# Passing the second layer's normalized activations through DRAM as one fp32 tensor and splitting them into high and low parts inside the second input projection

A Trainium2 kernel in raw Bass, reviewed for correctness before it was run.

## The reference

~~~python
import math
import jax, jax.numpy as jnp
from jax import lax
import numpy as np
D_MODEL = 1024
BATCH = 1
SEQ = 2048
DEPTH = 2
CHUNK = 64
Q_BLOCK = 128
ROPE_THETA = 10000.0
EPS = 1e-6
DIFF_HEADS = 4
DIFF_HEAD_DIM = 64
DIFF_V_DIM = 2 * DIFF_HEAD_DIM
DIFF_QK = DIFF_HEADS * 2 * DIFF_HEAD_DIM
DIFF_WIDTH = DIFF_HEADS * DIFF_V_DIM
POOL_WINDOWS = (2, 4, 8, 16)
POOL_GROUPS = len(POOL_WINDOWS)
POOL_WIDTH = D_MODEL // 2
POOL_GROUP_DIM = POOL_WIDTH // POOL_GROUPS
AB_WIDTH = DIFF_WIDTH + POOL_WIDTH
AB_IN = 2 * DIFF_QK + DIFF_WIDTH + POOL_WIDTH + AB_WIDTH
SWA_HEADS = 16
SWA_KV_HEADS = 2
SWA_GROUP = SWA_HEADS // SWA_KV_HEADS
SWA_HEAD_DIM = 64
SWA_WIDTH = SWA_HEADS * SWA_HEAD_DIM
SWA_KV = SWA_KV_HEADS * SWA_HEAD_DIM
SWA_WINDOW = 128
WINDOW_CHUNKS = SWA_WINDOW // CHUNK
C_IN = SWA_WIDTH + 2 * SWA_KV + SWA_WIDTH
N_EVEN = (DEPTH + 1) // 2
N_ODD = DEPTH // 2
kernel_name = "hybrid_diffattn_pool_swa_sandwich"
def rmsnorm(x, g):
    xf = x.astype(jnp.float32)
    y = xf * lax.rsqrt(jnp.mean(xf * xf, axis=-1, keepdims=True) + EPS)
    return (y * g.astype(jnp.float32)).astype(x.dtype)
def rope_tables(length, dim):
    inv_freq = ROPE_THETA ** (-jnp.arange(0, dim, 2, dtype=jnp.float32) / dim)
    pos = jnp.arange(length, dtype=jnp.float32)
    ang = pos[:, None] * inv_freq[None, :]
    ang = jnp.concatenate([ang, ang], axis=-1)
    return jnp.cos(ang), jnp.sin(ang)
def apply_rope(x, cos, sin):
    extra = x.ndim - 3
    c = cos.reshape(cos.shape[0], *([1] * extra), cos.shape[1])
    s = sin.reshape(sin.shape[0], *([1] * extra), sin.shape[1])
    xf = x.astype(jnp.float32)
    x1, x2 = jnp.split(xf, 2, axis=-1)
    rot = jnp.concatenate([-x2, x1], axis=-1)
    return (xf * c + rot * s).astype(x.dtype)
def diff_attention(q, k, v, lam):
    B, L, H, _, Dh = q.shape
    nb = L // Q_BLOCK
    scale = Dh ** -0.5
    qb = jnp.moveaxis(q.reshape(B, nb, Q_BLOCK, H, 2, Dh), 1, 0)
    key_chunk = jnp.arange(L) // CHUNK
    def block(args):
        qi, i = args
        s = jnp.einsum('bqhcd,bkhcd->bhcqk', qi, k).astype(jnp.float32) * scale
        q_chunk = (i * Q_BLOCK + jnp.arange(Q_BLOCK)) // CHUNK
        mask = key_chunk[None, :] <= q_chunk[:, None]
        s = jnp.where(mask[None, None, None], s, -jnp.inf)
        p = jax.nn.softmax(s, axis=-1)
        a = p[:, :, 0] - lam * p[:, :, 1]
        return jnp.einsum('bhqk,bkhd->bqhd', a.astype(v.dtype), v)
    o = lax.map(block, (qb, jnp.arange(nb)))
    return jnp.moveaxis(o, 0, 1).reshape(B, L, H, v.shape[-1])
def multiscale_pool(u, w, scale):
    B, L, _ = u.shape
    ug = u.reshape(B, L, POOL_GROUPS, POOL_GROUP_DIM)
    outs = []
    for g, win in enumerate(POOL_WINDOWS):
        xg = ug[:, :, g].astype(jnp.float32)
        csum = jnp.cumsum(xg, axis=1)
        lag = jnp.pad(csum[:, :L - win], ((0, 0), (win, 0), (0, 0)))
        count = jnp.minimum(jnp.arange(1, L + 1), win).astype(jnp.float32)
        outs.append((csum - lag) / count[None, :, None] - xg)
    d = jnp.stack(outs, axis=2).astype(u.dtype)
    y = jnp.einsum('blgc,gcd->blgd', d, w)
    return y.reshape(B, L, POOL_WIDTH) * scale
def banded(t, nc):
    B = t.shape[0]
    tc = t.reshape(B, nc, CHUNK, t.shape[2], t.shape[3])
    tp = jnp.pad(tc, ((0, 0), (WINDOW_CHUNKS - 1, 0), (0, 0), (0, 0), (0, 0)))
    return jnp.concatenate([tp[:, j:j + nc] for j in range(WINDOW_CHUNKS)], axis=2)
def swa_sinks(q, k, v, sinks):
    B, L, H, Dh = q.shape
    nc = L // CHUNK
    qc = q.reshape(B, nc, CHUNK, SWA_KV_HEADS, SWA_GROUP, Dh)
    kb, vb = banded(k, nc), banded(v, nc)
    s = jnp.einsum('bnqhgd,bnkhd->bnhgqk', qc, kb).astype(jnp.float32) * (Dh ** -0.5)
    key_chunk = (jnp.arange(nc)[:, None] - (WINDOW_CHUNKS - 1)
                 + jnp.arange(WINDOW_CHUNKS * CHUNK)[None, :] // CHUNK)
    valid = key_chunk >= 0
    s = jnp.where(valid[None, :, None, None, None, :], s, -jnp.inf)
    sink = sinks.astype(jnp.float32).reshape(SWA_KV_HEADS, SWA_GROUP)[None, None, :, :, None, None]
    m = jnp.maximum(jnp.max(s, axis=-1, keepdims=True), sink)
    p = jnp.exp(s - m)
    p = p / (jnp.sum(p, axis=-1, keepdims=True) + jnp.exp(sink - m))
    o = jnp.einsum('bnhgqk,bnkhd->bnqhgd', p.astype(v.dtype), vb)
    return o.reshape(B, L, H * Dh)
def layer_ab(h, w_in, w_out, lam_p, subln, pool_w, pool_scale, lambda_init, cos, sin):
    B, L, _ = h.shape
    proj = h @ w_in
    q, k, v, u, gate = jnp.split(
        proj, [DIFF_QK, 2 * DIFF_QK, 2 * DIFF_QK + DIFF_WIDTH,
               2 * DIFF_QK + DIFF_WIDTH + POOL_WIDTH], axis=-1)
    q = apply_rope(q.reshape(B, L, DIFF_HEADS, 2, DIFF_HEAD_DIM), cos, sin)
    k = apply_rope(k.reshape(B, L, DIFF_HEADS, 2, DIFF_HEAD_DIM), cos, sin)
    v = v.reshape(B, L, DIFF_HEADS, DIFF_V_DIM)
    lp = lam_p.astype(jnp.float32)
    lam = jnp.exp(jnp.sum(lp[0] * lp[1])) - jnp.exp(jnp.sum(lp[2] * lp[3])) + lambda_init
    a = diff_attention(q, k, v, lam)
    a = (rmsnorm(a, subln) * (1.0 - lambda_init)).reshape(B, L, DIFF_WIDTH)
    b = multiscale_pool(u, pool_w, pool_scale)
    y = jnp.concatenate([a, b], axis=-1) * jax.nn.silu(gate)
    return y @ w_out
def layer_c(h, w_in, w_out, sinks, cos, sin):
    B, L, _ = h.shape
    proj = h @ w_in
    q, k, v, gate = jnp.split(
        proj, [SWA_WIDTH, SWA_WIDTH + SWA_KV, SWA_WIDTH + 2 * SWA_KV], axis=-1)
    q = apply_rope(q.reshape(B, L, SWA_HEADS, SWA_HEAD_DIM), cos, sin)
    k = apply_rope(k.reshape(B, L, SWA_KV_HEADS, SWA_HEAD_DIM), cos, sin)
    v = v.reshape(B, L, SWA_KV_HEADS, SWA_HEAD_DIM)
    o = swa_sinks(q, k, v, sinks)
    return (o * jax.nn.silu(gate)) @ w_out
def setup_inputs(seed: int = 0) -> dict:
    key = jax.random.key(seed)
    ks = jax.random.split(key, 12)
    f32 = jnp.float32
    nrm = lambda k, shape, s: jax.random.normal(k, shape, f32) * s
    return {
        "x": nrm(ks[0], (BATCH, SEQ, D_MODEL), 1.0),
        "norm_pre": 1.0 + nrm(ks[1], (DEPTH, D_MODEL), 0.05),
        "norm_post": 1.0 + nrm(ks[2], (DEPTH, D_MODEL), 0.05),
        "ab_w_in": nrm(ks[3], (N_EVEN, D_MODEL, AB_IN), D_MODEL ** -0.5),
        "ab_w_out": nrm(ks[4], (N_EVEN, AB_WIDTH, D_MODEL), AB_WIDTH ** -0.5),
        "diff_lambda": nrm(ks[5], (N_EVEN, 4, DIFF_HEAD_DIM), 0.1),
        "diff_subln": 1.0 + nrm(ks[6], (N_EVEN, DIFF_V_DIM), 0.05),
        "pool_w": nrm(ks[7], (N_EVEN, POOL_GROUPS, POOL_GROUP_DIM, POOL_GROUP_DIM), POOL_GROUP_DIM ** -0.5),
        "pool_scale": 1.0 + nrm(ks[8], (N_EVEN, POOL_WIDTH), 0.1),
        "c_w_in": nrm(ks[9], (N_ODD, D_MODEL, C_IN), D_MODEL ** -0.5),
        "c_w_out": nrm(ks[10], (N_ODD, SWA_WIDTH, D_MODEL), SWA_WIDTH ** -0.5),
        "c_sinks": nrm(ks[11], (N_ODD, SWA_HEADS), 0.5),
    }
def reference(x, norm_pre, norm_post, ab_w_in, ab_w_out, diff_lambda, diff_subln,
              pool_w, pool_scale, c_w_in, c_w_out, c_sinks):
    cos, sin = rope_tables(x.shape[1], DIFF_HEAD_DIM)
    h = x
    for i in range(DEPTH):
        hn = rmsnorm(h, norm_pre[i])
        j = i // 2
        if i % 2 == 0:
            lambda_init = 0.8 - 0.6 * math.exp(-0.3 * i)
            y = layer_ab(hn, ab_w_in[j], ab_w_out[j], diff_lambda[j], diff_subln[j],
                         pool_w[j], pool_scale[j], lambda_init, cos, sin)
        else:
            y = layer_c(hn, c_w_in[j], c_w_out[j], c_sinks[j], cos, sin)
        h = h + rmsnorm(y, norm_post[i])
    return h
_drawn_inputs = setup_inputs
def setup_inputs(seed=0):
    import zlib
    import numpy as np
    out = dict(_drawn_inputs(seed))
    spreads = {}
    factors = {'c_sinks': 8.0}
    for name, (base, spread) in spreads.items():
        noise = np.random.default_rng([zlib.crc32(name.encode()), seed]).standard_normal(out[name].shape)
        drawn = base * np.exp(spread * noise) if base else spread * noise
        out[name] = __import__('jax').numpy.asarray(drawn.astype(out[name].dtype))
    for name, factor in factors.items():
        out[name] = (out[name] * factor).astype(out[name].dtype)
    return out
~~~

## The kernel before

This version passed the check below.

Parts that the change does not touch are left out, as marked.

~~~python
from contextlib import ExitStack
import numpy as np
import concourse.bass as bass
from concourse import mybir
F32 = mybir.dt.float32
F32R = mybir.dt.float32r
ALU = mybir.AluOpType
ACT = mybir.ActivationFunctionType
AX = mybir.AxisListType
P = 128
SEQ = 2048
DM = 1024
KT = DM // P
TT = SEQ // P
SB = 512
NSB = SEQ // SB
EPS = 1e-6
ROPE_THETA = 10000.0
HEADS0 = 4
HD = 64
QK0, V0, U0 = 512, 512, 512
G0 = {"q": 0, "k": 4, "v": 8, "u": 12, "gate": 16}
G1 = {"q": 0, "k": 8, "v": 9, "gate": 10}
NG0, NG1 = 24, 18
WINDOWS = (2, 4, 8, 16)
LAMBDA_INIT = 0.2
# ... lines 27 to 39 left out
class Core:
    def __init__(self):
        self.spent = []
    def semaphore(self, nc, ctx, name):
        made = ctx.enter_context(nc.semaphore(name))
# ... lines 45 to 55 left out
def phase_constants(nc, c, a):
    with ExitStack() as ctx:
        lam_in = ctx.enter_context(nc.sbuf_tensor("lam_in", [P, 4, HD], F32))
        lam_prod = ctx.enter_context(nc.sbuf_tensor("lam_prod", [P, 2, HD], F32))
        lam_sum = ctx.enter_context(nc.sbuf_tensor("lam_sum", [P, 2], F32))
        lam_exp = ctx.enter_context(nc.sbuf_tensor("lam_exp", [P, 2], F32))
        subln_in = ctx.enter_context(nc.sbuf_tensor("subln_in", [P, 1], F32))
        loaded = c.semaphore(nc, ctx, ("const_loaded"))
        zeroed = c.semaphore(nc, ctx, ("const_zeroed"))
        step = c.semaphore(nc, ctx, ("const_step"))
        exped = c.semaphore(nc, ctx, ("const_exped"))
# ... lines 67 to 91 left out
        def _(dve):
# ... lines 93 to 101 left out
            dve.scalar_tensor_tensor(c.lam[:, 1:2], lam_exp[:, 1:2], LAMBDA_INIT, lam_exp[:, 0:1],
                                     ALU.subtract, ALU.subtract).then_inc(step, 1)
            dve.wait_ge(step, 3)
        @block.scalar
# ... lines 106 to 108 left out
def norm_and_transpose(nc, c, src, gain, hn_hi, hn_lo):
    with ExitStack() as ctx:
        def sb(name, shape, dt=F32):
            return ctx.enter_context(nc.sbuf_tensor(name, shape, dt))
        def sem(name):
            return c.semaphore(nc, ctx, (name))
# ... lines 115 to 145 left out
        def _(act):
# ... lines 147 to 154 left out
            def evacuate(b, i, t):
                act.wait_ge(turned[b], i + 1)
                act.activation(hn_hi[cols(t, 0)], bank(b, 0)[:].rearrange("p (k n) -> p k n", k=4), ACT.Copy)
                act.activation(hn_hi[cols(t, 1)], bank(b, 1)[:].rearrange("p (k n) -> p k n", k=4), ACT.Copy
# ... lines 159 to 170 left out
        def _(dve):
            def scale(b, i):
                dve.wait_ge(rstd_ready[b], i + 1)
                dve.wait_ge(turned[b], i + 1)
                dve.scalar_tensor_tensor(xs[b][:], x[b][:], rstd[b][:], g[:], ALU.mult, ALU.mult
                                         ).then_inc(scaled[b], 1)
            def evacuate(b, i, t):
                dve.wait_ge(hi_ready[b], i + 1)
                for h in range(2):
                    lo = dve.tensor_tensor(hn_lo[cols(t, h)], bank(b, h)[:].rearrange("p (k n) -> p k n", k=4),
                                           hn_hi[cols(t, h)].bitcast(F32), ALU.subtract)
                lo.then_inc(lo_ready[b], 1)
            dve.wait_ge(g_loaded, 16)
            dve.wait_ge(rstd_ready[0], 1)
# ... lines 185 to 197 left out
        def _(pe):
            def turn(b, i):
                pe.wait_ge(scaled[b], i + 1)
                for k in range(KT):
                    tr = pe.transpose(bank(b, k // 4)[:, (k % 4) * P:(k % 4 + 1) * P],
                                      xs[b][:, k * P:(k + 1) * P], c.ident[:])
                tr.then_inc(turned[b], 1)
            turn(0, 0)
            turn(1, 0)
# ... lines 207 to 210 left out
def in_projection(nc, name, c, w, hn_hi, hn_lo, parts, out, load=None):
    groups = sum(2 * n for n, _, _ in parts)
    w_groups = w.rearrange("(k p) n -> p k n", p=P)
    with ExitStack() as ctx:
        def sb(nm, shape, dt=F32):
            return ctx.enter_context(nc.sbuf_tensor(f"{name}_{nm}", shape, dt))
        def sem(nm):
            return c.semaphore(nc, ctx, (f"{name}_{nm}"))
# ... lines 219 to 221 left out
        w_lo = [sb(f"w_lo{b}", [P, KT, P], F32R) for b in range(2)]
        stage = [sb(f"stage{s}", [P, SB]) for s in range(NSB)]
        direct = [sb(f"direct{r}", [P, SB]) for r in range(2)]
        rotated = [sb(f"rotated{r}", [P, SB]) for r in range(2)]
        tables = sem("tables_loaded")
        hn_loaded = [sem(f"hn_loaded{s}") for s in range(NSB)]
        w_loaded = [sem(f"w_loaded{b}") for b in range(2)]
        hi_ready = [sem(f"w_hi_ready{b}") for b in range(2)]
        lo_ready = [sem(f"w_lo_ready{b}") for b in range(2)]
        product = [sem(f"product{b}") for b in range(2)]
        bank_free = [sem(f"bank_free{b}") for b in range(2)]
        roped = sem("roped")
        stored = [sem(f"stored{s}") for s in range(NSB)]
# ... lines 235 to 256 left out
        def _(sp):
# ... lines 258 to 261 left out
            for b in range(2):
                load_w(b, b)
            if load is not None:
                for s in range(NSB):
                    for half in range(SB // SD):
                        tok = slice(s * SB + half * SD, s * SB + (half + 1) * SD)
                        for dst, srct in ((hn_hi, load[0]), (hn_lo, load[1])):
                            sp.dma_start(dst[:, :, tok].bitcast(F32), srct[s * SB // SD + half].bitcast(F32)
                                         ).then_inc(hn_loaded[s], 16)
            sp.dma_start(cos[:], c.rope_cos).then_inc(tables, 16)
            sp.dma_start(sin[:], c.rope_sin).then_inc(tables, 16)
            def step(n, m, b, r, kind, last):
                if not last:
                    sp.wait_ge(lo_ready[b], m + 1)
                    load_w(n + 2, b)
                for s in range(NSB):
                    if kind in ("query", "rope"):
                        sp.wait_ge(roped, 4 * r + s + 3)
                    else:
                        sp.wait_ge(bank_free[b], 4 * m + s + 5)
                    sp.dma_start(out[n, :, s * SB:(s + 1) * SB], stage[s][:]).then_inc(stored[s], 16)
            walk(sp, step)
            for s in range(NSB):
                sp.wait_ge(stored[s], 16 * (groups + 1))
        @block.scalar
        def _(act):
# ... lines 288 to 290 left out
            def split(m, b):
                act.wait_ge(w_loaded[b], 16 * (m + 1))
                act.activation(w_hi[b][:], w_raw[b][:], ACT.Copy).then_inc(hi_ready[b], 1)
            split(0, 0)
            act.wait_ge(w_loaded[1], 16)
            act.activation(w_hi[1][:], w_raw[1][:], ACT.Copy).then_inc(hi_ready[1], 1)
            def step(n, m, b, r, kind, last):
                for s in range(NSB):
                    if kind not in ("query", "rope"):
                        act.wait_ge(product[b], 4 * m + s + 1)
                        act.wait_ge(stored[s], 16 * (n + 1))
                        act.activation(stage[s][:], c.bank[4 * b + s][:],
                                       ACT.Silu if kind == "silu" else ACT.Copy).then_inc(bank_free[b], 1)
                if not last:
                    act.wait_ge(product[b], 4 * m + 4)
# ... lines 306 to 322 left out
                                           ).then_inc(roped, 1)
                if not last:
                    split(m + 1, b)
            walk(pool, step)
        @block.vector
        def _(dve):
            dve.wait_ge(tables, 32)
            def step(n, m, b, r, kind, last):
                if kind not in ("query", "rope"):
                    return
                for s in range(NSB):
                    dve.wait_ge(product[b], 4 * m + s + 1)
                    dve.wait_ge(roped, 4 * r + s + 1)
# ... lines 336 to 343 left out
            walk(dve, step)
        @block.tensor
        def _(pe):
            def step(n, m, b, r, kind, last):
                pe.wait_ge(lo_ready[b], m + 1)
                for s in range(NSB):
                    pe.wait_ge(bank_free[b], 4 * m + s + 1)
                    tok = slice(s * SB, (s + 1) * SB)
                    for k in range(KT):
                        bank = c.bank[4 * b + s][:]
                        pe.matmul(bank, w_hi[b][:, k], hn_hi[:, k, tok], start=(k == 0), stop=False)
                        pe.matmul(bank, w_hi[b][:, k], hn_lo[:, k, tok], start=False, stop=False)
                        mm = pe.matmul(bank, w_lo[b][:, k], hn_hi[:, k, tok], start=False, stop=(k == KT - 1))
                    mm.then_inc(product[b], 1)
            if load is not None:
                for s in range(NSB):
                    pe.wait_ge(hn_loaded[s], 64)
            walk(pe, step)
def differential_attention(nc, c, proj, o_out):
    CH = 512
    STEPS = 2 * TT // 2
    UNITS = 2 * TT
    def chunks(u):
# ... lines 367 to 369 left out
    CHUNKS = chunk_base[UNITS]
# ... lines 371 to 383 left out
    with ExitStack() as ctx:
        def sb(name, shape, dt=F32):
            return ctx.enter_context(nc.sbuf_tensor("da_" + name, shape, dt))
        def sem(name):
            return c.semaphore(nc, ctx, ("da_" + name))
# ... lines 389 to 433 left out
        LOADS = 80
        STATS = sum(3 if len(chunks(u)) > 1 else 1 for u in range(UNITS))
# ... lines 436 to 438 left out
        def _(sp):
            for r in range(2):
                sp.sem_inc(stored[r], 16)
            with sp.Fori(0, 2) as i:
                def load(g):
                    h, j, r = g // 8, g % 8, g % 2
                    tok = slice(j * 2 * P, (j + 1) * 2 * P)
# ... lines 446 to 460 left out
                for g in range(2, STEPS + 4):
                    if g < STEPS:
                        sp.wait_ge(split_lo, STEPS * i + g - 1)
                        sp.sem_inc(sp_passed, 1)
                        sp.wait_ge(turned, turns * i + turn_of["v", g - 2] + 1)
                        sp.sem_inc(sp_passed, 1)
                        load(g)
# ... lines 468 to 501 left out
        def _(act):
            act.preload_act_table_set("natural_log_exp_and_others")
            with act.Fori(0, 2) as i:
                def split(g):
# ... lines 506 to 510 left out
                    act.activation(q_hi[r][:], raw_q[r][:], ACT.Copy)
                    act.activation(k_take[r][:].bitcast(F32R), raw_k[r][:], ACT.Copy, scale=c.lower[:]).then_inc(split_hi, 1)
                def values_hi(g):
                    t = turn_of["v", g]
                    act.wait_ge(turned, turns * i + t + 1)
                    act.activation(v_hi[g // 8][:, 2 * (g % 8):2 * (g % 8) + 2, :],
                                   t_bank[t % 2][:, 0:2 * P].rearrange("p (k n) -> p k n", n=P), ACT.Copy
# ... lines 518 to 523 left out
                def exponentials(u, n):
                    at, keys = chunks(u)[n]
                    for m in range(2):
                        s = 2 * (chunk_base[u] + n) + m
                        if n == 0 and m == 0 and u >= 3:
                            last = len(chunks(u - 3)) - 1
                            act.wait_ge(turned, turns * i + turn_of[u - 3, last] + 1)
                        act.wait_ge(maxed, 2 * CHUNKS * i + s + 1)
                        act.activation(probs[u % 3][:, m, at:at + keys], s_bank[s % 4][:, 0:keys], ACT.Exp,
                                       bias=neg_max[u % 2][:, m, n:n + 1], accum_out=sums[u % 2][:, m, n:n + 1]
                                       ).then_inc(exped, 1)
                def weights_hi(u, n):
                    at, keys = chunks(u)[n]
                    t = turn_of[u, n]
                    if n == 0 and u % 2 == 0 and u >= 4:
                        act.wait_ge(output, STEPS * i + u // 2 - 1)
                    act.wait_ge(turned, turns * i + t + 1)
                    act.activation(wt_hi[u // 2 % 2][:, at // P:(at + keys) // P, (u % 2) * P:(u % 2 + 1) * P],
                                   t_bank[t % 2][:, 0:keys].rearrange("p (k n) -> p k n", n=P), ACT.Copy
                                   ).then_inc(turned_hi, 1)
                def take_output(g):
                    act.wait_ge(output, STEPS * i + g + 1)
                    act.wait_ge(stored[g % 2], 16 * (STEPS // 2) * i + 16 * (g // 2 + 1))
                    act.activation(o_stage[g % 2][:], o_bank[g % 2][:, 0:2 * P], ACT.Copy).then_inc(staged, 1)
                split(0)
                values_hi(0)
# ... lines 550 to 565 left out
        def _(dve):
            with dve.Fori(0, 2) as i:
                def values_lo(g):
# ... lines 569 to 571 left out
                    dve.tensor_tensor(v_lo[g // 8][:, tiles, :], t_bank[t % 2][:, 0:2 * P].rearrange("p (k n) -> p k n", n=P),
                                      v_hi[g // 8][:, tiles, :].bitcast(F32), ALU.subtract).then_inc(turned_lo, 1)
                def chain(ins, u, n):
                    ins.then_inc(stat, 1)
# ... lines 576 to 655 left out
        def _(pe):
            with pe.Fori(0, 2) as i:
# ... lines 658 to 660 left out
                def turn_values(g):
# ... lines 662 to 664 left out
                    for k in range(2):
                        tr = pe.transpose(t_bank[t % 2][:, k * P:(k + 1) * P], raw_v[g % 2][:, k * P:(k + 1) * P], c.ident[:])
                    tr.then_inc(turned, 1)
                def score(u, n):
                    h, g = u // TT, u // 2
# ... lines 670 to 684 left out
                def turn_weights(u, n):
# ... lines 686 to 692 left out
                    for k in range(keys // P):
                        tr = pe.transpose(t_bank[t % 2][:, k * P:(k + 1) * P],
                                          probs[u % 3][:, 0, at + k * P:at + (k + 1) * P], c.ident[:])
                    tr.then_inc(turned, 1)
                def values(g, part, parts):
                    h, j, r = g // 8, g % 8, g % 2
# ... lines 699 to 724 left out
def pooling(nc, c, proj, w, edge, b_out):
    PAD = 16
    NGR = len(WINDOWS)
    with ExitStack() as ctx:
        def sb(name, shape, dt=F32):
            return ctx.enter_context(nc.sbuf_tensor("pl_" + name, shape, dt))
        def sem(name):
            return c.semaphore(nc, ctx, ("pl_" + name))
# ... lines 733 to 749 left out
        def _(sp):
# ... lines 751 to 756 left out
            for g in range(NGR):
                for s in range(NSB):
                    sp.wait_ge(staged, NSB * g + s + 1)
                    sp.dma_start(b_out[g, :, s * SB:(s + 1) * SB], stage[s][:]).then_inc(stored[s], 16)
            for s in range(NSB):
                sp.wait_ge(stored[s], 16 * NGR)
        @block.gpsimd
        def _(pool):
# ... lines 765 to 767 left out
            pool.wait_ge(w_hi_ready, 1)
            pool.tensor_tensor(w_lo[:], w_raw[:], w_hi[:].bitcast(F32), ALU.subtract).then_inc(w_lo_ready, 1)
            for g in range(NGR):
                pool.wait_ge(hi_ready, g + 1)
# ... lines 772 to 799 left out
        def _(act):
            act.wait_ge(consts, 32)
            act.activation(w_hi[:], w_raw[:], ACT.Copy).then_inc(w_hi_ready, 1)
            def take(g):
                for s in range(NSB):
                    act.wait_ge(product, NSB * g + s + 1)
                    if g >= 1:
                        act.wait_ge(stored[s], 16 * g)
                    act.activation(stage[s][:], c.bank[4 * (g % 2) + s][:], ACT.Copy, scale=c.pool_scale[:, g:g + 1]
                                   ).then_inc(staged, 1)
            for g in range(NGR):
                act.wait_ge(differed, g + 1)
                if g >= 2:
                    act.wait_ge(product, NSB * (g - 1))
                act.activation(d_hi[g % 2][:], diff[g % 2][:], ACT.Copy).then_inc(hi_ready, 1)
                if g >= 1:
                    take(g - 1)
            take(NGR - 1)
        @block.tensor
        def _(pe):
            pe.wait_ge(w_lo_ready, 1)
            for g in range(NGR):
                pe.wait_ge(lo_ready, g + 1)
                for s in range(NSB):
                    if g >= 2:
                        pe.wait_ge(staged, NSB * (g - 2) + s + 1)
                    bank, tok = c.bank[4 * (g % 2) + s][:], slice(s * SB, (s + 1) * SB)
                    pe.matmul(bank, w_hi[:, g], d_hi[g % 2][:, tok], start=True, stop=False)
                    pe.matmul(bank, w_hi[:, g], d_lo[g % 2][:, tok], start=False, stop=False)
                    pe.matmul(bank, w_lo[:, g], d_hi[g % 2][:, tok], start=False, stop=True).then_inc(product, 1)
SD = 256
NSD = SEQ // SD
def output_projection(nc, c, name, w, y_in, x_in, gain_post, h_out, heads=None, gain_pre=None, hn_out=None):
# ... lines 833 to 835 left out
    HALF = KT // 2
    with ExitStack() as ctx:
        def sb(nm, shape, dt=F32):
            return ctx.enter_context(nc.sbuf_tensor(f"{name}_{nm}", shape, dt))
        def sem(nm):
            return c.semaphore(nc, ctx, (f"{name}_{nm}"))
# ... lines 842 to 852 left out
        if heads:
            gate = [sb(f"gate{p}", [P, KT, SD]) for p in range(2)]
            square, rms = sb("square", [P, HALF, SD]), sb("rms", [P, HALF, SD])
        if hn_out is not None:
            g_pre = sb("g_pre", [P, DM])
            xs = sb("xs", [P, DM])
            n_hi, n_lo = sb("n_hi", [P, KT, SD], F32R), sb("n_lo", [P, KT, SD], F32R)
        gains_loaded = sem("gains_loaded")
        w_loaded = [sem(f"w_loaded{q}") for q in range(2)]
        w_hi_ready, w_lo_ready = sem("w_hi_ready"), sem("w_lo_ready")
        y_loaded = [sem(f"y_loaded{p}") for p in range(2)]
        x_loaded = [sem(f"x_loaded{q}") for q in range(2)]
        squared, summed = sem("squared"), sem("summed")
# ... lines 866 to 868 left out
        b_lo_ready, o_lo_ready = sem("b_lo_ready"), sem("o_lo_ready")
        product = sem("product")
        sums, sum_ready, post_ln, post_ready = sem("sums"), sem("sum_ready"), sem("post_ln"), sem("post_ready")
        post_done = sem("post_done")
        h_ready = sem("h_ready")
        h_sum, pre_ln, pre_ready = sem("h_sum"), sem("pre_ln"), sem("pre_ready")
        xs_ready, turned, n_hi_ready, n_lo_ready = sem("xs_ready"), sem("turned"), sem("n_hi_ready"), sem("n_lo_ready")
        h_stored = [sem(f"h_stored{q}") for q in range(2)]
        n_stored = sem("n_stored")
        passed = sem("passed")
        block = ctx.enter_context(nc.Block())
        y_bank, t_bank, m_bank = c.bank[0:4], c.bank[4:6], c.bank[6:8]
        Y_LOADS = 16 * (3 if heads else 1)
        def walk(slot, drain):
            def run(i, eng_first, eng_last):
                for p in range(2):
                    for q in range(2):
                        back = 2 * p + q
                        def lacks(tiles_back=0, blocks_ahead=0):
                            return (eng_first and back < tiles_back) or (eng_last and p + blocks_ahead > 1)
                        slot(i, p, q, 4 * i + back, 2 * i + p, lacks)
            return run
        def passes(eng, slot, drain=None):
            run = walk(slot, drain)
            run(0, True, False)
# ... lines 894 to 900 left out
        o_rows, b_rows = slice(0, HALF), slice(HALF, KT)
        @block.sync
        def _(sp):
            sp.dma_start(g_post[:], bcast_row(gain_post, DM)).then_inc(gains_loaded, 16)
            if hn_out is not None:
                sp.dma_start(g_pre[:], bcast_row(gain_pre, DM)).then_inc(gains_loaded, 16)
                sp.sem_inc(n_stored, 32)
            for q in range(2):
                sp.sem_inc(h_stored[q], 16)
            def load_y(s, p):
                tok = bass.ds(s * SD, SD)
                if heads:
                    for dst, src in ((y[p][:, o_rows], heads[0]), (y[p][:, b_rows], heads[1]), (gate[p][:], y_in)):
                        sp.dma_start(dst, src[:, :, tok].rearrange("f p t -> p f t")).then_inc(y_loaded[p], 16)
                else:
                    sp.dma_start(y[p][:], y_in[:, :, tok].rearrange("f p t -> p f t")).then_inc(y_loaded[p], 16)
# ... lines 917 to 926 left out
                    load_x(1, 1)
            def store_h(t, q):
                sp.wait_ge(h_ready, t + 1)
                sp.sem_inc(passed, 1)
                sp.dma_start(h_tiles[t], h[q][:]).then_inc(h_stored[q], 16)
            def store_n(s):
                sp.wait_ge(n_lo_ready, 2 * s + 2)
                sp.sem_inc(passed, 1)
                for half, n in ((0, n_hi), (1, n_lo)):
                    sp.dma_start(hn_out[half, s].bitcast(F32), n[:].bitcast(F32)).then_inc(n_stored, 16)
            def slot(i, p, q, t, s, lacks):
                if q == 0 and not lacks(blocks_ahead=2):
                    sp.wait_ge(o_lo_ready, s + 1)
                    sp.sem_inc(passed, 1)
                    sp.wait_ge(b_lo_ready, s + 1)
                    sp.sem_inc(passed, 1)
# ... lines 943 to 947 left out
                if hn_out is not None and q == 1 and not lacks(tiles_back=3):
                    store_n(s - 1)
            def drain():
                store_h(TT - 1, 1)
                if hn_out is not None:
                    store_n(NSD - 1)
                    sp.wait_ge(n_stored, 32 * (NSD + 1))
                for q in range(2):
                    sp.wait_ge(h_stored[q], 16 * (TT // 2 + 1))
            passes(sp, slot, drain)
        @block.gpsimd
        def _(pool):
            for k in range(KT):
                pool.wait_ge(w_hi_ready, k + 1)
                pool.tensor_tensor(w_lo[:, k], h[k % 2][:], w_hi[:, k].bitcast(F32), ALU.subtract).then_inc(w_lo_ready, 1)
            def b_side(s, p, loads):
                if heads:
# ... lines 965 to 991 left out
        def _(act):
            act.preload_act_table_set("natural_log_exp_and_others")
            for k in range(KT):
                act.wait_ge(w_loaded[k % 2], 16 * (k // 2 + 1))
                act.activation(w_hi[:, k], h[k % 2][:], ACT.Copy).then_inc(w_hi_ready, 1)
            def squares(s, p, loads):
                if heads:
# ... lines 999 to 1008 left out
            def his(s, p, loads):
                if heads:
                    act.wait_ge(b_gated, s + 1)
                else:
                    act.wait_ge(y_loaded[p], Y_LOADS * loads)
                act.activation(y_hi[p][:, b_rows], y[p][:, b_rows], ACT.Copy).then_inc(b_hi_ready, 1)
                if heads:
                    act.wait_ge(o_gated, s + 1)
                act.activation(y_hi[p][:, o_rows], y[p][:, o_rows], ACT.Copy).then_inc(o_hi_ready, 1)
            def post(t, q):
                act.wait_ge(product, t + 1)
# ... lines 1020 to 1028 left out
                    act.wait_ge(h_ready, t + 1)
                    act.activation(junk[:], h[q][:], ACT.Square, accum_out=ss[q][:, 3:4]).then_inc(h_sum, 1)
                    act.wait_ge(h_sum, t + 1)
                    act.activation(ln[q][:, 1:2], ss[q][:, 3:4], ACT.Ln, bias=c.eps[:], scale=1.0 / DM).then_inc(pre_ln, 1)
                    act.wait_ge(pre_ln, t + 1)
                    act.activation(rstd[q][:, 1:2], ln[q][:, 1:2], ACT.Exp, scale=-0.5).then_inc(pre_ready, 1)
            def norm_hi(t, q, s):
                if hn_out is not None:
                    if q == 0:
                        act.wait_ge(n_stored, 32 * (s + 1))
                    act.wait_ge(turned, t + 1)
                    for m in range(2):
                        hi = act.activation(n_hi[:, 4 * m:4 * m + 4, q * P:(q + 1) * P],
                                            t_bank[m][:].rearrange("p (k n) -> p k n", k=4), ACT.Copy)
                    hi.then_inc(n_hi_ready, 1)
            squares(0, 0, 1)
            rms_of_heads(0)
            his(0, 0, 1)
            def slot(i, p, q, t, s, lacks):
                if not lacks(tiles_back=1):
                    post(t - 1, 1 - q)
                if not lacks(blocks_ahead=1):
                    if q == 0:
                        squares(s + 1, 1 - p, i + 1 + p)
                    else:
                        rms_of_heads(s + 1)
                if not lacks(tiles_back=2):
                    norm_hi(t - 2, q, s - 1)
                if not lacks(tiles_back=1):
                    pre(t - 1, 1 - q)
                if not lacks(blocks_ahead=1) and q == 1:
                    his(s + 1, 1 - p, i + 1 + p)
            def drain():
                post(TT - 1, 1)
                norm_hi(TT - 2, 0, NSD - 1)
                pre(TT - 1, 1)
                norm_hi(TT - 1, 1, NSD - 1)
            passes(act, slot, drain)
        @block.vector
        def _(dve):
            dve.wait_ge(gains_loaded, 32 if hn_out is not None else 16)
            def subln(s, p):
                if heads:
# ... lines 1072 to 1087 left out
                z.then_inc(post_done, 1)
            def pre(t, q):
                if hn_out is not None:
                    dve.wait_ge(pre_ready, t + 1)
                    dve.scalar_tensor_tensor(xs[:], h[q][:], rstd[q][:, 1:2], g_pre[:], ALU.mult, ALU.mult
                                             ).then_inc(xs_ready, 1)
            def norm_lo(t, q):
                if hn_out is not None:
                    dve.wait_ge(n_hi_ready, t + 1)
                    for m in range(2):
                        where = (slice(None), slice(4 * m, 4 * m + 4), slice(q * P, (q + 1) * P))
                        lo = dve.tensor_tensor(n_lo[where], t_bank[m][:].rearrange("p (k n) -> p k n", k=4),
                                               n_hi[where].bitcast(F32), ALU.subtract)
                    lo.then_inc(n_lo_ready, 1)
            subln(0, 0)
            o_lo(0, 0)
            def slot(i, p, q, t, s, lacks):
                if not lacks(tiles_back=1):
                    post(t - 1, 1 - q, 2 * i + p + (1 if q == 1 else 0))
                if not lacks(blocks_ahead=1) and q == 1:
                    subln(s + 1, 1 - p)
                if not lacks(tiles_back=2):
                    norm_lo(t - 2, q)
                if not lacks(tiles_back=1):
                    pre(t - 1, 1 - q)
                if not lacks(blocks_ahead=1) and q == 1:
                    o_lo(s + 1, 1 - p)
            def drain():
                post(TT - 1, 1, TT // 2)
                norm_lo(TT - 2, 0)
                pre(TT - 1, 1)
                norm_lo(TT - 1, 1)
            passes(dve, slot, drain)
        @block.tensor
        def _(pe):
            def head_sums(s, ):
                if heads:
                    if not isinstance(s, int) or s > 0:
# ... lines 1126 to 1136 left out
                    mm = pe.matmul(bank, y_lo[p][:, k, tok], w_hi[:, k, cols], start=False, stop=(k == KT - 1))
                if m == 1:
                    mm.then_inc(product, 1)
            def turn(t):
                if hn_out is not None:
                    if not isinstance(t, int) or t > 0:
                        pe.wait_ge(n_lo_ready, t)
                    pe.wait_ge(xs_ready, t + 1)
                    for k in range(KT):
                        tr = pe.transpose(t_bank[k // 4][:, (k % 4) * P:(k % 4 + 1) * P], xs[:, k * P:(k + 1) * P],
                                          c.ident[:])
                    tr.then_inc(turned, 1)
            head_sums(0)
            pe.wait_ge(w_lo_ready, KT)
# ... lines 1151 to 1166 left out
def sliding_window_attention(nc, c, proj, y_out):
    BT = 256
    BLOCKS = SEQ // BT
    PER = 8
    BATCHES = BLOCKS * PER
    UN = 4
    HEADS1 = 16
    KEEP = HD + BT
    PIECES = 4
    with ExitStack() as ctx:
        def sb(name, shape, dt=F32):
            return ctx.enter_context(nc.sbuf_tensor("sw_" + name, shape, dt))
        def sem(name):
            return c.semaphore(nc, ctx, ("sw_" + name))
# ... lines 1181 to 1215 left out
        QKV = 80
        def by_head(q, heads):
            return q[:, :, heads].rearrange("p c h t -> p h c t")
        def chunked(q, heads):
            return q[:, heads].rearrange("p h (c t) -> p h c t", t=HD)
        def passes(eng, slot, drain=None):
            def run(i, first, last):
                for p in range(2):
# ... lines 1224 to 1237 left out
        def _(sp):
            for p in range(2):
                sp.sem_inc(stored[p], 16)
            def load(B, p, first=False):
                skip = HD if first else 0
                tok = bass.ds(B * BT, BT)
# ... lines 1244 to 1261 left out
            def slot(i, p, j, b, lacks):
                B = 2 * i + p
# ... lines 1264 to 1278 left out
        def _(pool):
# ... lines 1280 to 1287 left out
            def split_k(B, p):
                pool.wait_ge(k_hi_ready, B + 1)
                pool.tensor_tensor(k_stack[p][:], raw_k[p][:], k_take[:], ALU.subtract).then_inc(k_ready, 1)
            def normalize(b, r):
                pool.wait_ge(inverted, b + 1)
# ... lines 1293 to 1307 left out
        def _(act):
            def split_q(B, p, piece, loads):
                heads = slice(4 * piece, 4 * piece + 4)
                act.wait_ge(qkv_loaded[p], QKV * loads)
                act.activation(by_head(q_hi[p], heads), chunked(raw_q[p], heads), ACT.Copy).then_inc(q_hi_ready, 1)
            def split_k(B, p):
                act.activation(k_take[:].bitcast(F32R), raw_k[p][:], ACT.Copy, scale=c.lower[:]).then_inc(k_hi_ready, 1)
            def values_hi(B, p):
                act.wait_ge(v_turned, B + 1)
                act.activation(v_hi[p][:], v_bank[:].rearrange("p (w k d) -> p w k d", w=4, k=2).unsqueeze(3)
                               .to_broadcast([P, 4, 2, 2, HD]), ACT.Copy).then_inc(v_hi_ready, 1)
            def exponentials(b, p, j):
                r = j % 4
# ... lines 1321 to 1325 left out
            def weights_hi(b, r):
                act.wait_ge(turned, b + 1)
                act.activation(wt_hi[r][:], t_bank[r][:], ACT.Copy).then_inc(turned_hi, 1)
            act.preload_act_table_set("natural_log_exp_and_others")
            act.wait_ge(cleared, 2)
# ... lines 1331 to 1334 left out
            def slot(i, p, j, b, lacks):
# ... lines 1336 to 1338 left out
                if not lacks(ahead=1):
                    B = 2 * i + p + 1
# ... lines 1341 to 1350 left out
        def _(dve):
            for half in range(2):
                rows = slice(half * HD, (half + 1) * HD)
                dve.tensor_copy(sink[rows], c.sinks[rows].rearrange("p (k u m) -> p k u m", k=2, m=2)[:, :, :, half])
                dve.tensor_scalar(neg_sink[rows], c.sinks[rows].rearrange("p (k u m) -> p k u m", k=2, m=2)[:, :, :, half],
                                  -1.0, None, ALU.mult).then_inc(sinks_ready, 1)
            dve.wait_ge(sinks_ready, 2)
            def values_lo(B, p):
                dve.wait_ge(v_hi_ready, B + 1)
                windows = v_bank[:].rearrange("p (w k d) -> p w k d", w=4, k=2)
                for twice in range(2):
                    lo = dve.tensor_tensor(v_lo[p][:, :, :, twice], windows, v_hi[p][:, :, :, twice].bitcast(F32),
                                           ALU.subtract)
                lo.then_inc(v_ready, 1)
            def maxima(b, j):
                r, kv = j % 4, j % 2
# ... lines 1367 to 1378 left out
            def weights_lo(b, r):
                dve.wait_ge(turned_hi, b + 1)
                dve.tensor_tensor(wt_lo[r][:], t_bank[r][:], wt_hi[r][:].bitcast(F32), ALU.subtract).then_inc(turned_lo, 1)
            def take(b, p, j, B_loads, stores):
                kv, tok = j % 2, slice((j // 2) * HD, (j // 2 + 1) * HD)
# ... lines 1384 to 1415 left out
        def _(pe):
# ... lines 1417 to 1440 left out
            def turn_weights(b, j, lacks):
# ... lines 1442 to 1444 left out
                for u in range(UN):
                    tr = pe.transpose(t_bank[j % 2][:, u * P:(u + 1) * P], probs[j % 4][:, u], c.ident[:])
                tr.then_inc(turned, 1)
            def values(b, p, j, lacks):
                n, kv, r = j // 2, j % 2, j % 2
# ... lines 1450 to 1457 left out
            def slot(i, p, j, b, lacks):
                B = 2 * i + p
# ... lines 1460 to 1477 left out
def build(nc, a, out):
    def dram(name, shape, dt=F32):
        return nc.dram_tensor(name, shape, dt).ap()
    proj0, proj1 = dram("proj0", (NG0, P, SEQ)), dram("proj1", (NG1, P, SEQ))
    heads0, pooled0 = dram("heads0", (4, P, SEQ)), dram("pooled0", (4, P, SEQ))
    h1 = dram("h1", (SEQ, DM))
    hn1 = dram("hn1", (2, NSD, P, KT, SD), F32R)
    y1 = dram("y1", (KT, P, SEQ))
    c = Core()
    c.rope_cos, c.rope_sin = a["rope_cos"], a["rope_sin"]
    with ExitStack() as ctx:
        def sb(name, shape, dt=F32):
            return ctx.enter_context(nc.sbuf_tensor(name, shape, dt))
        c.bank = [ctx.enter_context(nc.psum_tensor(f"bank{i}", [P, SB], F32)) for i in range(8)]
# ... lines 1492 to 1496 left out
        with ExitStack() as layer:
            hn_hi = layer.enter_context(nc.sbuf_tensor("hn0_hi", [P, KT, SEQ], F32R))
            hn_lo = layer.enter_context(nc.sbuf_tensor("hn0_lo", [P, KT, SEQ], F32R))
# ... lines 1500 to 1503 left out
        output_projection(nc, c, "out0", a["ab_w_out"][0], proj0[G0["gate"]:G0["gate"] + KT], a["x"][0],
                          a["norm_post"][0], h1, heads=(heads0, pooled0), gain_pre=a["norm_pre"][1], hn_out=hn1)
        c.clear_spent(nc)
        with ExitStack() as layer:
            hn_hi = layer.enter_context(nc.sbuf_tensor("hn1_hi", [P, KT, SEQ], F32R))
            hn_lo = layer.enter_context(nc.sbuf_tensor("hn1_lo", [P, KT, SEQ], F32R))
            in_projection(nc, "in1", c, a["c_w_in"][0], hn_hi, hn_lo, PARTS1, proj1, load=(hn1[0], hn1[1]))
        sliding_window_attention(nc, c, proj1, y1)
        output_projection(nc, c, "out1", a["c_w_out"][0], y1, h1, a["norm_post"][1], out[0])
_INS = ["x", "norm_pre", "norm_post", "ab_w_in", "ab_w_out", "diff_lambda", "diff_subln",
        "pool_w", "pool_scale", "c_w_in", "c_w_out", "c_sinks"]
def kernel(**inputs):
    import concourse.bacc as bacc
# ... lines 1517 to 1522 left out
    args = {name[3:]: nc.dram_tensor(name, array.shape, mybir.dt.from_np(array.dtype), kind="ExternalInput").ap()
            for name, array in arrays.items()}
    out = nc.dram_tensor("out_0", (1, SEQ, DM), F32, kind="ExternalOutput").ap()
# ... lines 1526 to 1529 left out
~~~

## The change

The first output projection used to split the transposed, normalized activations into F32R high and low halves and store both. It now has ACT stage one fp32 copy in `n_stage`, which is stored once per 256-token block. That halves the DRAM traffic for `hn1`, frees SBUF and takes a PSUM read off DVE. The second input projection loads the fp32 values straight into the `hn_lo` buffer. ACT rounds them into `hn_hi`, DVE subtracts in place to leave the remainder in `hn_lo`, and PE waits per 512-token slice on `hn_split[s]`.

~~~diff
--- before.py
+++ after.py
@@ -224,8 +224,10 @@
         direct = [sb(f"direct{r}", [P, SB]) for r in range(2)]
         rotated = [sb(f"rotated{r}", [P, SB]) for r in range(2)]
         tables = sem("tables_loaded")
         hn_loaded = [sem(f"hn_loaded{s}") for s in range(NSB)]
+        hn_hi_ready = [sem(f"hn_hi_ready{s}") for s in range(NSB)]
+        hn_split = [sem(f"hn_split{s}") for s in range(NSB)]
         w_loaded = [sem(f"w_loaded{b}") for b in range(2)]
         hi_ready = [sem(f"w_hi_ready{b}") for b in range(2)]
         lo_ready = [sem(f"w_lo_ready{b}") for b in range(2)]
         product = [sem(f"product{b}") for b in range(2)]
@@ -264,11 +266,10 @@
             if load is not None:
                 for s in range(NSB):
                     for half in range(SB // SD):
                         tok = slice(s * SB + half * SD, s * SB + (half + 1) * SD)
-                        for dst, srct in ((hn_hi, load[0]), (hn_lo, load[1])):
-                            sp.dma_start(dst[:, :, tok].bitcast(F32), srct[s * SB // SD + half].bitcast(F32)
-                                         ).then_inc(hn_loaded[s], 16)
+                        sp.dma_start(hn_lo[:, :, tok].bitcast(F32), load[s * SB // SD + half]
+                                     ).then_inc(hn_loaded[s], 16)
             sp.dma_start(cos[:], c.rope_cos).then_inc(tables, 16)
             sp.dma_start(sin[:], c.rope_sin).then_inc(tables, 16)
             def step(n, m, b, r, kind, last):
                 if not last:
@@ -293,8 +294,13 @@
                 act.activation(w_hi[b][:], w_raw[b][:], ACT.Copy).then_inc(hi_ready[b], 1)
             split(0, 0)
             act.wait_ge(w_loaded[1], 16)
             act.activation(w_hi[1][:], w_raw[1][:], ACT.Copy).then_inc(hi_ready[1], 1)
+            if load is not None:
+                for s in range(NSB):
+                    tok = slice(s * SB, (s + 1) * SB)
+                    act.wait_ge(hn_loaded[s], 16 * SB // SD)
+                    act.activation(hn_hi[:, :, tok], hn_lo[:, :, tok].bitcast(F32), ACT.Copy).then_inc(hn_hi_ready[s], 1)
             def step(n, m, b, r, kind, last):
                 for s in range(NSB):
                     if kind not in ("query", "rope"):
                         act.wait_ge(product[b], 4 * m + s + 1)
@@ -325,8 +331,14 @@
                     split(m + 1, b)
             walk(pool, step)
         @block.vector
         def _(dve):
+            if load is not None:
+                for s in range(NSB):
+                    tok = slice(s * SB, (s + 1) * SB)
+                    dve.wait_ge(hn_hi_ready[s], 1)
+                    dve.tensor_tensor(hn_lo[:, :, tok], hn_lo[:, :, tok].bitcast(F32), hn_hi[:, :, tok].bitcast(F32),
+                                      ALU.subtract).then_inc(hn_split[s], 1)
             dve.wait_ge(tables, 32)
             def step(n, m, b, r, kind, last):
                 if kind not in ("query", "rope"):
                     return
@@ -346,19 +358,18 @@
         def _(pe):
             def step(n, m, b, r, kind, last):
                 pe.wait_ge(lo_ready[b], m + 1)
                 for s in range(NSB):
+                    if load is not None:
+                        pe.wait_ge(hn_split[s], 1)
                     pe.wait_ge(bank_free[b], 4 * m + s + 1)
                     tok = slice(s * SB, (s + 1) * SB)
                     for k in range(KT):
                         bank = c.bank[4 * b + s][:]
                         pe.matmul(bank, w_hi[b][:, k], hn_hi[:, k, tok], start=(k == 0), stop=False)
                         pe.matmul(bank, w_hi[b][:, k], hn_lo[:, k, tok], start=False, stop=False)
                         mm = pe.matmul(bank, w_lo[b][:, k], hn_hi[:, k, tok], start=False, stop=(k == KT - 1))
                     mm.then_inc(product[b], 1)
-            if load is not None:
-                for s in range(NSB):
-                    pe.wait_ge(hn_loaded[s], 64)
             walk(pe, step)
 def differential_attention(nc, c, proj, o_out):
     CH = 512
     STEPS = 2 * TT // 2
@@ -855,9 +866,9 @@
             square, rms = sb("square", [P, HALF, SD]), sb("rms", [P, HALF, SD])
         if hn_out is not None:
             g_pre = sb("g_pre", [P, DM])
             xs = sb("xs", [P, DM])
-            n_hi, n_lo = sb("n_hi", [P, KT, SD], F32R), sb("n_lo", [P, KT, SD], F32R)
+            n_stage = sb("n_stage", [P, KT, SD])
         gains_loaded = sem("gains_loaded")
         w_loaded = [sem(f"w_loaded{q}") for q in range(2)]
         w_hi_ready, w_lo_ready = sem("w_hi_ready"), sem("w_lo_ready")
         y_loaded = [sem(f"y_loaded{p}") for p in range(2)]
@@ -871,9 +882,9 @@
         sums, sum_ready, post_ln, post_ready = sem("sums"), sem("sum_ready"), sem("post_ln"), sem("post_ready")
         post_done = sem("post_done")
         h_ready = sem("h_ready")
         h_sum, pre_ln, pre_ready = sem("h_sum"), sem("pre_ln"), sem("pre_ready")
-        xs_ready, turned, n_hi_ready, n_lo_ready = sem("xs_ready"), sem("turned"), sem("n_hi_ready"), sem("n_lo_ready")
+        xs_ready, turned, n_staged = sem("xs_ready"), sem("turned"), sem("n_staged")
         h_stored = [sem(f"h_stored{q}") for q in range(2)]
         n_stored = sem("n_stored")
         passed = sem("passed")
         block = ctx.enter_context(nc.Block())
@@ -903,9 +914,9 @@
         def _(sp):
             sp.dma_start(g_post[:], bcast_row(gain_post, DM)).then_inc(gains_loaded, 16)
             if hn_out is not None:
                 sp.dma_start(g_pre[:], bcast_row(gain_pre, DM)).then_inc(gains_loaded, 16)
-                sp.sem_inc(n_stored, 32)
+                sp.sem_inc(n_stored, 16)
             for q in range(2):
                 sp.sem_inc(h_stored[q], 16)
             def load_y(s, p):
                 tok = bass.ds(s * SD, SD)
@@ -929,12 +940,11 @@
                 sp.wait_ge(h_ready, t + 1)
                 sp.sem_inc(passed, 1)
                 sp.dma_start(h_tiles[t], h[q][:]).then_inc(h_stored[q], 16)
             def store_n(s):
-                sp.wait_ge(n_lo_ready, 2 * s + 2)
+                sp.wait_ge(n_staged, 2 * s + 2)
                 sp.sem_inc(passed, 1)
-                for half, n in ((0, n_hi), (1, n_lo)):
-                    sp.dma_start(hn_out[half, s].bitcast(F32), n[:].bitcast(F32)).then_inc(n_stored, 16)
+                sp.dma_start(hn_out[s], n_stage[:]).then_inc(n_stored, 16)
             def slot(i, p, q, t, s, lacks):
                 if q == 0 and not lacks(blocks_ahead=2):
                     sp.wait_ge(o_lo_ready, s + 1)
                     sp.sem_inc(passed, 1)
@@ -950,9 +960,9 @@
             def drain():
                 store_h(TT - 1, 1)
                 if hn_out is not None:
                     store_n(NSD - 1)
-                    sp.wait_ge(n_stored, 32 * (NSD + 1))
+                    sp.wait_ge(n_stored, 16 * (NSD + 1))
                 for q in range(2):
                     sp.wait_ge(h_stored[q], 16 * (TT // 2 + 1))
             passes(sp, slot, drain)
         @block.gpsimd
@@ -1031,17 +1041,17 @@
                     act.wait_ge(h_sum, t + 1)
                     act.activation(ln[q][:, 1:2], ss[q][:, 3:4], ACT.Ln, bias=c.eps[:], scale=1.0 / DM).then_inc(pre_ln, 1)
                     act.wait_ge(pre_ln, t + 1)
                     act.activation(rstd[q][:, 1:2], ln[q][:, 1:2], ACT.Exp, scale=-0.5).then_inc(pre_ready, 1)
-            def norm_hi(t, q, s):
+            def stage_norm(t, q, s):
                 if hn_out is not None:
                     if q == 0:
-                        act.wait_ge(n_stored, 32 * (s + 1))
+                        act.wait_ge(n_stored, 16 * (s + 1))
                     act.wait_ge(turned, t + 1)
                     for m in range(2):
-                        hi = act.activation(n_hi[:, 4 * m:4 * m + 4, q * P:(q + 1) * P],
-                                            t_bank[m][:].rearrange("p (k n) -> p k n", k=4), ACT.Copy)
-                    hi.then_inc(n_hi_ready, 1)
+                        n = act.activation(n_stage[:, 4 * m:4 * m + 4, q * P:(q + 1) * P],
+                                           t_bank[m][:].rearrange("p (k n) -> p k n", k=4), ACT.Copy)
+                    n.then_inc(n_staged, 1)
             squares(0, 0, 1)
             rms_of_heads(0)
             his(0, 0, 1)
             def slot(i, p, q, t, s, lacks):
@@ -1052,18 +1062,18 @@
                         squares(s + 1, 1 - p, i + 1 + p)
                     else:
                         rms_of_heads(s + 1)
                 if not lacks(tiles_back=2):
-                    norm_hi(t - 2, q, s - 1)
+                    stage_norm(t - 2, q, s - 1)
                 if not lacks(tiles_back=1):
                     pre(t - 1, 1 - q)
                 if not lacks(blocks_ahead=1) and q == 1:
                     his(s + 1, 1 - p, i + 1 + p)
             def drain():
                 post(TT - 1, 1)
-                norm_hi(TT - 2, 0, NSD - 1)
+                stage_norm(TT - 2, 0, NSD - 1)
                 pre(TT - 1, 1)
-                norm_hi(TT - 1, 1, NSD - 1)
+                stage_norm(TT - 1, 1, NSD - 1)
             passes(act, slot, drain)
         @block.vector
         def _(dve):
             dve.wait_ge(gains_loaded, 32 if hn_out is not None else 16)
@@ -1090,34 +1100,22 @@
                 if hn_out is not None:
                     dve.wait_ge(pre_ready, t + 1)
                     dve.scalar_tensor_tensor(xs[:], h[q][:], rstd[q][:, 1:2], g_pre[:], ALU.mult, ALU.mult
                                              ).then_inc(xs_ready, 1)
-            def norm_lo(t, q):
-                if hn_out is not None:
-                    dve.wait_ge(n_hi_ready, t + 1)
-                    for m in range(2):
-                        where = (slice(None), slice(4 * m, 4 * m + 4), slice(q * P, (q + 1) * P))
-                        lo = dve.tensor_tensor(n_lo[where], t_bank[m][:].rearrange("p (k n) -> p k n", k=4),
-                                               n_hi[where].bitcast(F32), ALU.subtract)
-                    lo.then_inc(n_lo_ready, 1)
             subln(0, 0)
             o_lo(0, 0)
             def slot(i, p, q, t, s, lacks):
                 if not lacks(tiles_back=1):
                     post(t - 1, 1 - q, 2 * i + p + (1 if q == 1 else 0))
                 if not lacks(blocks_ahead=1) and q == 1:
                     subln(s + 1, 1 - p)
-                if not lacks(tiles_back=2):
-                    norm_lo(t - 2, q)
                 if not lacks(tiles_back=1):
                     pre(t - 1, 1 - q)
                 if not lacks(blocks_ahead=1) and q == 1:
                     o_lo(s + 1, 1 - p)
             def drain():
                 post(TT - 1, 1, TT // 2)
-                norm_lo(TT - 2, 0)
                 pre(TT - 1, 1)
-                norm_lo(TT - 1, 1)
             passes(dve, slot, drain)
         @block.tensor
         def _(pe):
             def head_sums(s, ):
@@ -1139,9 +1137,9 @@
                     mm.then_inc(product, 1)
             def turn(t):
                 if hn_out is not None:
                     if not isinstance(t, int) or t > 0:
-                        pe.wait_ge(n_lo_ready, t)
+                        pe.wait_ge(n_staged, t)
                     pe.wait_ge(xs_ready, t + 1)
                     for k in range(KT):
                         tr = pe.transpose(t_bank[k // 4][:, (k % 4) * P:(k % 4 + 1) * P], xs[:, k * P:(k + 1) * P],
                                           c.ident[:])
@@ -1480,9 +1478,9 @@
         return nc.dram_tensor(name, shape, dt).ap()
     proj0, proj1 = dram("proj0", (NG0, P, SEQ)), dram("proj1", (NG1, P, SEQ))
     heads0, pooled0 = dram("heads0", (4, P, SEQ)), dram("pooled0", (4, P, SEQ))
     h1 = dram("h1", (SEQ, DM))
-    hn1 = dram("hn1", (2, NSD, P, KT, SD), F32R)
+    hn1 = dram("hn1", (NSD, P, KT, SD))
     y1 = dram("y1", (KT, P, SEQ))
     c = Core()
     c.rope_cos, c.rope_sin = a["rope_cos"], a["rope_sin"]
     with ExitStack() as ctx:
@@ -1506,9 +1504,9 @@
         c.clear_spent(nc)
         with ExitStack() as layer:
             hn_hi = layer.enter_context(nc.sbuf_tensor("hn1_hi", [P, KT, SEQ], F32R))
             hn_lo = layer.enter_context(nc.sbuf_tensor("hn1_lo", [P, KT, SEQ], F32R))
-            in_projection(nc, "in1", c, a["c_w_in"][0], hn_hi, hn_lo, PARTS1, proj1, load=(hn1[0], hn1[1]))
+            in_projection(nc, "in1", c, a["c_w_in"][0], hn_hi, hn_lo, PARTS1, proj1, load=hn1)
         sliding_window_attention(nc, c, proj1, y1)
         output_projection(nc, c, "out1", a["c_w_out"][0], y1, h1, a["norm_post"][1], out[0])
 _INS = ["x", "norm_pre", "norm_post", "ab_w_in", "ab_w_out", "diff_lambda", "diff_subln",
         "pool_w", "pool_scale", "c_w_in", "c_w_out", "c_sinks"]
~~~

## The check

The check is the build for the chip, then a run in the instruction-level simulator with its race detector on. The run must end, and the outputs must be finite and agree with the reference within bounds. The ways it can end:

A. it passes
B. a data race: two accesses to the same memory (SBUF, PSUM or DRAM) that nothing orders, a PSUM bank conflict among them
C. a semaphore race: a wait that different increments can meet, or an increment or clear that is not ordered with a wait and can change what the wait sees
D. deadlock or hang: instructions wait on each other for ever, whether the build finds the cycle, the simulator stops, or the run times out
E. NaN or inf turns up in an output or on the way
F. wrong values: finite, but they differ from the reference by more than the check allows
G. a read of memory that was never written or still holds another tile's data, or an access out of bounds
H. the build refuses the kernel: no space, an operand or instruction that the hardware rules do not allow, or a check of the builder such as low-precision accumulation
I. the chip stops the program with an error

## The review, before the run

**`xs` in the output projection (least trust).** DVE `pre(t-1)` overwrites `xs` while PE `turn(t-2)` may still be reading it. The deleted `norm_lo(t-2)` used to sit just before `pre` and waited on `n_hi_ready`, which covered this hazard.

The remaining wait is `dve.wait_ge(pre_ready, t + 1)`. ACT's slot runs `stage_norm(t - 2, q, s - 1)` before `pre(t - 1, 1 - q)`. `stage_norm(t-2)` waits `turned >= t-1`, so the `pre_ready` increment for t-1 follows the end of `turn(t-2)`. The drain keeps that order: `stage_norm(TT - 2...)`, then `pre(TT - 1, 1)`. Slot 1 runs `pre(0)` with no earlier reader. Closed.

The same chain proves DVE's own `pre(t-2)` complete, because `turn` waits `xs_ready`. Later writes of `h[q]` therefore keep their ordering.

**`t_bank`.** PE writes it in `turn(t)`, and only ACT reads it now. `pe.wait_ge(n_staged, t)` holds `turn(t)` until `stage_norm(t-1)` has finished its second copy. DVE no longer reads these banks, so there is one fewer conflict to guard.

**`n_stage`.**
- ACT writes half q of the block. SP stores after `n_staged >= 2s+2`, which is both tiles of block s.
- ACT reuses the buffer at q == 0 after `n_stored >= 16*(s+1)`. The initial 16 admits s=0, and store s-1 admits s.
- `store_n` runs at t = 3, 5, ..., 15 and once in the drain, eight times in all. 16 + 128 = 144 = `16 * (NSD + 1)`.
- Only one store is in flight at a time, so a partial DMA count cannot satisfy a wait.
- `stage_norm` runs for tiles 0 to 13 in slots and 14 and 15 in the drain, so 16 increments in all.

**Deadlock in the output projection.** Every replaced wait asks for something the old wait already implied, since `n_lo_ready` followed `n_hi_ready`. The dependency graph only loses edges.

**`hn_lo` and `hn_hi` in `in1`.**
- SP issues two DMAs per slice, at index `2s + half`, each of shape [P, 8, 256]. That gives 32 on `hn_loaded[s]`, and ACT waits `16 * SB // SD` = 32.
- ACT reads `hn_lo` as F32 and writes `hn_hi`. DVE waits `hn_hi_ready[s]`, which orders it after the DMA write and ACT's read.
- The in-place subtraction has identical patterns for input and output.
- PE waits `hn_split[s]` before each slice, which orders both operands. The semaphore is never decremented, so repeating the wait for later groups is safe.
- Four slices of 512 cover all 2048 tokens.

**Deadlock in `in1`.** ACT's new waits need only DMAs that SP issues before its step loop. DVE's need only ACT. Neither waits on PE first. PE's `lo_ready` comes from the weight split, which precedes ACT's new work.

**DRAM `hn1`.** It is written by the `out0` stores and read in `in1`. SP waits for the full `n_stored` before leaving `out0`. Shape [NSD, P, KT, SD] matches both sides, and both are F32, so no DMA cast arises.

**Dtypes and rules.** The F32R write from ACT Copy and the DVE subtract with F32 views follow forms already used in `norm_and_transpose`. The DMA into a `.bitcast(F32)` view of the F32R tensor was already accepted. Both DVE inputs start at partition 0. No PSUM or GpSimd rule is touched.

**Space.** `n_stage` takes 8 KiB per partition where two such buffers stood. `in_projection` gains eight semaphores in each call, unused in `in0`, and the output projection loses one. The allocator lines are not shown. A rough count of 120 for the first layer against the 256 on the core, of which some are reserved, leaves room, and `clear_spent` follows that layer. This is the one point that visible code does not fully close.

**Numerics.** The fp32 copy is exact. High is the same rounding and low the same difference as before, only computed later. With `load` absent, `in0` behaves as it did.

Chances: A 92%, B 2%, C 1%, D 1%, E 0.5%, F 1%, G 0.5%, H 1.5%, I 0.5%.

Forecast: A

## The result

The version passed the check.

## Why

The riskiest place is `xs` in the output projection. It is one buffer: DVE `pre` writes it and PE `turn` reads it. The deleted `norm_lo(t - 2, q)` waited on `n_hi_ready` just before `pre(t - 1, 1 - q)`, so its removal could have exposed the buffer.

The order still runs through ACT, as it already did when `stage_norm` was `norm_hi`:
- `stage_norm(t - 2, q, s - 1)` contains `act.wait_ge(turned, t + 1)`. Called for tile t-2, it returns only after `turn(t-2)` has finished.
- ACT's `pre(t - 1, 1 - q)` follows it and raises `pre_ready`.
- DVE's `dve.wait_ge(pre_ready, t + 1)` precedes the new write of `xs`.

The drain keeps this sequence. Swapping the two ACT calls would drop this chain and could let DVE overwrite `xs` under a running transpose, a data race (not run; PE's slot order is among the lines left out).

`t_bank` now has one reader. `pe.wait_ge(n_staged, t)` holds `turn(t)` until ACT has copied both banks of tile t-1. The increment sits on the second copy, `n.then_inc(n_staged, 1)`.

`n_stage` is single, so its counts must agree. SP gives 16 in advance and each of the eight stores adds 16. ACT waits for `16 * (s + 1)` before block s, which admits block 0 at once and each later block after the previous store. The last wait, `16 * (NSD + 1)`, is 144, which equals 16 + 8 × 16. Keeping the old advance of 32 would let ACT refill the buffer while a store still read it, and the final wait would be met one store early (not run).

In the second input projection, SP issues two loads per slice, so `hn_loaded[s]` ends at 32. ACT waits for `16 * SB // SD`, which is 32. A wait of 16 could be met by partial completions of both loads; the old 64 would never be reached (neither run).

`hn_lo` then has a straight chain. ACT reads it and raises `hn_hi_ready[s]`; DVE subtracts in place and raises `hn_split[s]`; PE waits for that before the matmuls of the slice. The deleted PE wait on `hn_loaded` could not have ordered PE after the subtraction. Input and output of the subtraction cover the same elements in the same order.

ACT's and DVE's new work comes before their step loops. ACT's new waits need loads that SP issues before its own loop, and DVE's need ACT's copies. Neither waits for PE.

The DRAM tensor is safe because SP waits for all stores at the end of `out0`, and SP also issues the later loads. The loads stay legal on SP because `hn_lo[:, :, tok].bitcast(F32)` matches the F32 source. The Trainium skill, "DMA: Bandwidth & Descriptors", says that a float32r destination counts as a cast and that only GpSimd DMAs may cast. Dropping the bitcast would risk a refusal by the build (not run).

The pass shows that the SBUF and semaphore budgets suffice, but not by what margin. It gives no error figure and no timing, so neither bit equality with the earlier version nor any gain in speed is settled. The loop body of `passes` and the waits before `load_x` are among the lines left out.

## On a chip

The staged fp32 value is now itself an ACT Copy, whereas before DVE took the remainder straight from PSUM and so absorbed whatever the ACT copy changed. The Trainium skill, "ScalarE: Activation LUTs", gives generation budgets (1 ULP for identity and similar functions) and not a bit-exactness statement for an fp32 Copy, so a small loss on silicon remains open. Nothing shown reports a run of this kernel on a chip.

## The review in hindsight

The forecast was right. The deciding step was to ask what the deleted `norm_lo` had been ordering besides its own data, and to find the remaining chain in ACT's call order: `stage_norm(t-2)` waits on `turned` before `pre` raises `pre_ready`. Carrying that order into the drain closed the most likely race. The counts for `n_stored` (144) and `hn_loaded` (32) were worked out with numbers, and they hold.

Two statements rested on less than the rest. "The fp32 copy is exact" was asserted without a line or a page behind it. The tolerance check passed, but it does not prove exactness. The count of "120 for the first layer" semaphores was a guess, since many declarations are left out; the review did mark this as the one point the visible code does not fully close, and the pass closed it.

## What to carry to other kernels

When a change deletes an instruction together with its wait, list every buffer that the wait protected, not only the one that the instruction wrote. Then find the remaining chain for each of them, through other engines' program order and in the drain as well as the loop. When the number of DMAs on a semaphore changes, recount the advance increment, the per-trip waits and the final wait together. If two DMAs in flight together share a semaphore, wait for their full sum, because intermediate values do not tell which bytes have landed.
